# A change to a kernel

A Trainium2 kernel in raw Bass. Each change is traced through the code before it is run; then its result is given, and at the end why.

## The inputs

From the reference program:

~~~python
D_MODEL = 1024
BATCH = 1
SEQ = 512
DEPTH = 1
N_ATTN_HEADS = 8
ATTN_HEAD_DIM = 64
ATTN_WIDTH = N_ATTN_HEADS * ATTN_HEAD_DIM
N_REC_HEADS = 4
REC_HEAD_DIM = 128
REC_WIDTH = N_REC_HEADS * REC_HEAD_DIM
D_MIX = ATTN_WIDTH + REC_WIDTH
IN_COLS = 3 * ATTN_WIDTH + N_ATTN_HEADS + 4 * REC_WIDTH
SPLIT_POINTS = (ATTN_WIDTH, 2 * ATTN_WIDTH, 3 * ATTN_WIDTH,
                3 * ATTN_WIDTH + N_ATTN_HEADS,
                3 * ATTN_WIDTH + N_ATTN_HEADS + REC_WIDTH,
                3 * ATTN_WIDTH + N_ATTN_HEADS + 2 * REC_WIDTH,
                3 * ATTN_WIDTH + N_ATTN_HEADS + 3 * REC_WIDTH)
D_FF = 2816
CONV_WIDTH = 3
FOX_BLOCK = 128
HGRN_CHUNK = 64
LN_EPS = 1e-5
RMS_EPS = 1e-6
DEEPNORM_ALPHA = (2.0 * DEPTH) ** 0.25
DEEPNORM_BETA = (8.0 * DEPTH) ** -0.25
GRID_W = 64
CTX_LEN = 256
HEAD_DIM = 64
NA_HEADS = 8
NA_WIDTH = NA_HEADS * HEAD_DIM
NA_WIN_H = 8
NA_WIN_W = 16
HY_WIDTH = D_MODEL // 2
HY_ORDER = 2
HY_SHORT = 3
HY_EMB = 33
HY_FFN = 64
def setup_inputs(seed=0):
    out = dict(first_inputs(seed))
    for name, value in second_inputs(seed + 1).items():
        if name != "x":
            out[name + "_2"] = value
    return out
def setup_inputs(seed=0):
    import zlib
    import numpy as np
    out = dict(_drawn_inputs(seed))
    spreads = {}
    factors = {'fox_f_bias': 2.877,
     'fox_norm_g': 2.912,
     'hgrn_norm_g': 5.23,
     'conv_b': 8.0,
     'norm1_g_2': 6.816,
     'norm2_g_2': 32.992,
     'na_rpb_2': 64.0,
     'hy_conv_b_2': 3.938,
     'hy_sin_freq_2': 3.057,
     'final_g_2': 7.89}
    for name, (base, spread) in spreads.items():
        noise = np.random.default_rng([zlib.crc32(name.encode()), seed]).standard_normal(out[name].shape)
        drawn = base * np.exp(spread * noise) if base else spread * noise
        out[name] = __import__('jax').numpy.asarray(drawn.astype(out[name].dtype))
    for name, factor in factors.items():
        out[name] = (out[name] * factor).astype(out[name].dtype)
    return out
~~~

## The kernel

This version passes the check below. Parts that the changes do not touch are left out, as marked.

~~~python
from collections import deque
from contextlib import ExitStack
import numpy as np
import concourse.bass as bass
from concourse import mybir
F32 = mybir.dt.float32
F32R = mybir.dt.float32r
I32 = mybir.dt.int32
ALU = mybir.AluOpType
ACT = mybir.ActivationFunctionType
AX = mybir.AxisListType
P = 128
S = 512
D = 1024
# ... lines 15 to 20 left out
PCOLS = {}
# ... lines 22 to 27 left out
        PCOLS[name] = at
        at += n
    return at
NPC = _cols()
# ... lines 32 to 64 left out
        self.free = deque((t, list(free)) for t in tiles)
    def take(self):
        return self.free.popleft()
    def give(self, tile, *toks):
        self.free.append((tile, list(toks)))
def build(nc, ins, out, debug=None):
    ctx = ExitStack()
    with ctx:
        count = [0]
        def sb(name, shape, dt=F32, st=ctx):
            count[0] += 1
            return st.enter_context(nc.sbuf_tensor(f"{name}_{count[0]}", shape, dt))
        def sem(name):
            count[0] += 1
            return ctx.enter_context(nc.semaphore(f"{name}_{count[0]}"))
        def dram(name, shape):
            return nc.dram_tensor(name, shape, F32, kind="Internal").ap()
        PE, AC, VE, PO, SP = (Queue(sem(n)) for n in ("pe", "act", "dve", "pool", "sp"))
        def load(q, dst, src, *waits):
            s = sem("ld")
            return q.dma(lambda e: e.dma_start(dst, src), s, 16, *waits)
        stores = []
        def store(q, dst, src, *waits):
            t = load(q, dst, src, *waits)
            stores.append(t)
            return t
        def dump(name, ap, *toks):
            if debug and name in debug:
                store(PO, debug[name], ap, *toks)
        def bar():
            return [PE.last(), AC.last(), VE.last(), PO.last()]
        banks = Ring([ctx.enter_context(nc.psum_tensor(f"ps{i}", [P, 512], F32)) for i in range(8)])
        X = sb("X", [P, 4, D])
        NRAW, NHL = 3, 2
        raw = [sb("raw", [P, 2048]) for _ in range(NRAW)]
        whi = [sb("whi", [P, 2048], F32R) for _ in range(NHL)]
        wlo = [sb("wlo", [P, 2048], F32R) for _ in range(NHL)]
        pc = sb("pc", [P, NPC])
        ident = sb("ident", [P, P])
# ... lines 104 to 111 stand in the diff
            a = PCOLS[name] + i
            return pc[0:rows, a:a + 1]
        t_pc = load(SP, pc[:, :], ins["pc"])
        t_id = load(SP, ident[:, :], ins["ident"])
        t_tri = load(SP, tri[:, :], ins["tri"])
        t_ones = VE(lambda e: e.memset(onesf[:, :], 1.0))
        t_eps = [VE(lambda e: e.memset(eps[:, 0:1], 1e-5)), VE(lambda e: e.memset(eps[:, 1:2], 1e-6))]
        plan = []
        def plan_n(name, n, kind="w"):
            for i in range(n):
# ... lines 122 to 136 stand in the diff
        for j in range(2):
            plan.append(("w", ins["w_nao"][j]))
            plan.append(("w", ins["w_hyo"][j]))
        plan_n("w_out", 4)
        for j in range(11):
            plan.append(("w", ins["ffn_w1"][j]))
            plan.append(("w", ins["ffn_w3"][j]))
        plan_n("ffn_w2", 11)
        raw_sem = [sem(f"raw{i}") for i in range(NRAW)]
        raw_free = {i: [] for i in range(-NRAW, 0)}
        issued = [0]
        def pump():
            while issued[0] < len(plan) and issued[0] - NRAW in raw_free:
                i = issued[0]
                slot = i % NRAW
                src, dst = plan[i][1], raw[slot][:, :]
                SP.dma(lambda e, a=dst, b=src: e.dma_start(a, b), raw_sem[slot], 0, raw_free[i - NRAW])
                issued[0] += 1
        def raw_tok(i):
            return (raw_sem[i % NRAW], 16 * (i // NRAW + 1))
        conv_at = [i for i, p_ in enumerate(plan) if p_[0] == "w"]
        ada_at = deque(i for i, p_ in enumerate(plan) if p_[0] == "ada")
        converted = []
        w_done = {-2: [], -1: []}
        def convert():
            j = len(converted)
            i = conv_at[j]
            assert i < issued[0], (i, issued[0])
            r, h, l = raw[i % NRAW], whi[j % NHL], wlo[j % NHL]
            th = AC(lambda e: e.activation(h[:, :], r[:, :], ACT.Copy), raw_tok(i), w_done[j - NHL])
            tl = VE(lambda e: e.tensor_tensor(l[:, :], r[:, :], h[:, :].bitcast(F32), ALU.subtract),
                    raw_tok(i), th, w_done[j - NHL])
            converted.append((h, l, [th, tl]))
# ... lines 170 to 175 stand in the diff
                convert()
            if len(converted) == j + 1 and j + 1 < len(conv_at) and conv_at[j + 1] < issued[0]:
                convert()
            used[0] += 1
            return j, *converted[j]
        def weights_done(j, tok):
            w_done[j] = [tok]
        def ada_chunk():
            i = ada_at.popleft()
            assert i < issued[0]
            return i, raw[i % NRAW], raw_tok(i)
        def ada_done(i, *toks):
            raw_free[i] = list(toks)
            pump()
        pump()
        def split(src, hi, lo, *w):
            th = AC(lambda e: e.activation(hi, src, ACT.Copy), *w)
            tl = VE(lambda e: e.tensor_tensor(lo, src, hi.bitcast(F32), ALU.subtract), *w, th)
            return [th, tl]
# ... lines 195 to 198 left out
        def stats(x, n, *w):
# ... lines 200 to 202 left out
            for t in range(n):
                bs = small[:, 32 + 12 * t:44 + 12 * t]
                a = [VE(lambda e, t=t, c=c, bs=bs: e.bn_stats(bs[:, 6 * c:6 * c + 6], x[:, t, 512 * c:512 * c + 512]), *w)
                     for c in range(2)]
                toks.append(VE(lambda e, t=t, bs=bs: e.bn_aggr(mv[:, t, :], bs.rearrange("p (a b) -> p a b", a=2)), a))
            ts = AC(lambda e: e.activation(rs, mv[:, :, 1], ACT.Sqrt, bias=eps[:, 0:1]), toks, t_eps)
            tr = VE(lambda e: e.reciprocal(rs, rs), ts)
            return mv, rs, tr
        def layer_norm(x, *w):
            mv, rs, tr = stats(x, 4, *w)
            return [VE(lambda e, t=t: e.tensor_scalar(x[:, t, :], x[:, t, :], mv[:, t, 0:1], rs[:, t:t + 1],
                                                      ALU.subtract, ALU.mult), tr) for t in range(4)]
        def rms_rows(x, n, dst, *w):
# ... lines 216 to 219 left out
            tr = VE(lambda e: e.reciprocal(rs, rs), ts)
# ... lines 221 to 236 left out
        def tok_major(nk, rows, xt, ncol, evac, per=4):
            for cg in range(ncol):
                bs = [banks.take() for _ in rows]
                for kg in range(nk // per):
                    j, h, l, tw = weights()
                    for r, (xh, xl, t) in enumerate(rows):
                        b, free = bs[r]
                        def go(e, b=b, t=t, kg=kg, h=h, l=l, xh=xh, xl=xl):
                            for kk in range(per):
                                k = kg * per + kk
                                m = mm3(e, b[:, :], xh[:, k, P * t:P * t + P], xl[:, k, P * t:P * t + P],
                                        h[:, 512 * kk:512 * kk + 512], l[:, 512 * kk:512 * kk + 512],
                                        k == 0, k == nk - 1)
                            return m
# ... lines 251 to 254 left out
        def chan_tile(xh, xl, xt, h, l, tw, m, nk=8, width=256, n=S):
            b, free = banks.take()
            def go(e):
                for k in range(nk):
                    a = k * width + P * m
                    o = mm3(e, b[:, 0:n], h[:, a:a + P], l[:, a:a + P], xh[:, k, 0:n], xl[:, k, 0:n],
                            k == 0, k == nk - 1)
                return o
            return b, PE(go, xt, tw, free)
        def bcast_row(dst, name, i=0, *w):
            return load(PO, dst, bass.AP(ins[name].tensor, D * i, [[0, P], [1, dst.shape[-1]]]), *w)
# ... lines 266 to 268 left out
        def load_tables(st, *w):
            tabs, toks = [], []
            for i in range(2):
                j, h, l, tw = weights()
                th = sb("tabh", [P, 2048], F32R, st)
                tl = sb("tabl", [P, 2048], F32R, st)
# ... lines 275 to 280 left out
        def filters():
            st = ExitStack()
# ... lines 283 to 297 left out
            def sine(b, bias, dst, tp):
# ... lines 299 to 301 left out
                tb = t
# ... lines 303 to 311 left out
            th, tb = sine(b, pcol("hy_b1", 0, 64), hid[0], tp)
# ... lines 313 to 315 left out
            th, tb = sine(b, pcol("hy_b2", 0, 64), hid[1], tp)
# ... lines 317 to 323 left out
            for n in range(2):
                t_pm = []
                for t in range(4):
                    got = []
                    for dr in range(2):
                        b, free = banks.take()
                        col = (2 * dr + n) * 512
# ... lines 331 to 334 left out
                        tv = VE(lambda e, b=b, m=m, di=di: e.tensor_tensor(m[:, :], b[:, :], dec[:, di, :], ALU.mult),
                                tp, t_dec, mf)
                        banks.give(b, tv)
                        if dr == 0 and t == 0:
                            tv = VE(lambda e, m=m, n=n: e.tensor_tensor(m[0:1, :], m[0:1, :], hyb[:, 512 * n:512 * n + 512],
                                                                        ALU.add), tv, t_hyb)
                        got.append((m, tv))
                    (mf_, tf), (mb_, tb_) = got
                    both = []
                    for i, op in ((0, ALU.add), (1, ALU.subtract)):
                        s, sf = sd.take()
                        tq = PO(lambda e, s=s, op=op, a=mf_, c=mb_: e.tensor_tensor(s[:, :], a[:, :], c[:, :], op),
                                tf, tb_, sf)
                        both.append(tq)
                        sp = split(s[:, :], pm[2 * i][:, t, :], pm[2 * i + 1][:, t, :], tq, pm_free)
# ... lines 350 to 353 left out
                for f in range(4):
                    for (thh, tll), pi, slot in ((tc, 0, f), (ts_, 2, 4 + f)):
                        b, free = banks.take()
                        def go(e, b=b, thh=thh, tll=tll, pi=pi, f=f):
                            for t in range(4):
                                a = 512 * t + P * f
                                m = mm3(e, b[:, :], thh[:, a:a + P], tll[:, a:a + P], pm[pi][:, t, :], pm[pi + 1][:, t, :],
                                        t == 0, t == 3)
                            return m
                        tp = PE(go, t_tab, t_pm, free)
                        k, kf = ko.take()
                        tv = VE(lambda e, b=b, k=k: e.tensor_scalar(k[:, :], b[:, :], 2.0 / 1024, None, ALU.mult), tp, kf)
                        banks.give(b, tv)
                        t_kd[n][slot] = load(PO, kd[n, slot], k[:, :], tv)
                        ko.give(k, t_kd[n][slot])
                pm_free = [tp]
            st.close()
            return [t for r in t_kd for t in r]
        kd_all = filters()
        m1 = ExitStack()
# ... lines 374 to 379 stand in the diff
        tmpt = [sb("tmp", [P, 512], F32, xts) for _ in range(4)]
        b0 = bar() + kd_all
        t_bg = bcast_row(bcg[:, :], "rows", 0)
        t_bb = bcast_row(bcb[:, :], "rows", 1)
        t_ln = layer_norm(X, t_x)
        tmp = Ring(tmpt, *b0)
        t_xt, tpl = to_channels(X, 4, xh, xl, lambda k: pcol("ln_emb_g", k), lambda k: pcol("ln_emb_b", k), tmp, t_ln,
                                b0, t_pc)
        t_X = []
        for t in range(4):
            a = PO(lambda e, t=t: e.tensor_tensor(X[:, t, :], X[:, t, :], bcg[:, :], ALU.mult), tpl, t_bg)
            t_X.append(PO(lambda e, t=t: e.tensor_tensor(X[:, t, :], X[:, t, :], bcb[:, :], ALU.add), a, t_bb))
        dump("x1", X[:, :, :], t_X)
        def chan_group(evac, n=2):
            for c in range(n):
# ... lines 395 to 398 left out
                weights_done(j, PE.last())
        t_q = {}
        def act_to(dst, func, scale=1.0):
            def f(i, b, tp):
                t = AC(lambda e: e.activation(dst[:, i, :], b[:, :], func, scale=scale), tp, b0)
                t_q.setdefault(id(dst), []).append(t)
                return t
            return f
        def ve_to(dst):
            def f(i, b, tp):
                t = VE(lambda e: e.tensor_copy(dst[:, i, :], b[:, :]), tp, b0)
                t_q.setdefault(id(dst), []).append(t)
                return t
            return f
        chan_group(act_to(qr, ACT.Silu))
        tok_major(8, [(xh, xl, t) for t in range(4)], t_xt, 1, lambda t, cg, b, tp: banks.give(b, act_to(gr, ACT.Silu)(t, b, tp)))
        def log_sigmoid(b, rows, bias, dst, tp, kdst=None):
# ... lines 416 to 418 left out
            ta = AC(lambda e: e.activation(u, z, ACT.Abs), tz, uf)
            te = AC(lambda e: e.activation(u, u, ACT.Exp, scale=-1.0), ta)
            tl = AC(lambda e: e.activation(u, u, ACT.Ln, bias=1.0), te)
            td = VE(lambda e: e.scalar_tensor_tensor(out=dst, in0=z, scalar=0.0, in1=u, op0=ALU.min, op1=ALU.subtract),
                    tl, b0)
            tk = td
            if kdst is not None:
                t1 = VE(lambda e: e.tensor_scalar(z, z, -1.0, 0.0, ALU.mult, ALU.min), td)
                t2 = VE(lambda e: e.tensor_tensor(z, z, u, ALU.subtract), t1)
                tk = AC(lambda e: e.activation(kdst, z, ACT.Exp), t2, b0)
# ... lines 429 to 432 left out
        b, tp = chan_tile(xh, xl, t_xt, h, l, tw, 0)
# ... lines 434 to 436 left out
        tz, tf, _ = log_sigmoid(b, 8, pcol("fbias", 0, 8), lfa[:, :], tp)
        banks.give(b, tz)
        t8 = PO(lambda e: e.memset(ones5[:, :], 1.0), b0)
        tsc = VE(lambda e: e.tensor_tensor_scan(nca[:, :], ones5[0:8, :], lfa[:, :], 0.0, ALU.mult, ALU.add), tf, t8)
        t_nca = VE(lambda e: e.tensor_scalar(nca[:, :], nca[:, :], -1.0, None, ALU.mult), tsc)
        t_g, t_kr = [], []
        def gate(i, b, tp):
            tz, tf, tk = log_sigmoid(b, P, 0.0, gc[:, i, :], tp, kr[:, i, :])
            for c in range(4):
                a = slice(P * c, P * c + P)
                t_g.append(VE(lambda e, a=a: e.tensor_tensor_scan(gc[:, i, a], ones5[:, a], gc[:, i, a], 0.0,
                                                                  ALU.mult, ALU.add), tf, t8))
# ... lines 449 to 451 left out
        chan_group(act_to(qa, ACT.Copy, 0.125))
        chan_group(ve_to(ka))
        tok_major(8, [(xh, xl, t) for t in range(4)], t_xt, 1, lambda t, cg, b, tp: banks.give(b, ve_to(va)(t, b, tp)))
        tok_major(8, [(xh, xl, t) for t in range(4)], t_xt, 1, lambda t, cg, b, tp: banks.give(b, act_to(vr, ACT.Copy)(t, b, tp)))
        for n_, t_ in (("qr", qr), ("gr", gr), ("qa", qa), ("ka", ka), ("va", va), ("vr", vr)):
            dump(n_, t_[:, :, :], t_q[id(t_)])
# ... lines 458 to 463 stand in the diff
        dd = [sb("dd", [P, 1024], F32, hs) for _ in range(3)]
        xx = [sb("xx", [P, 1024], F32, hs) for _ in range(3)]
        sc = sb("sc", [P, 4, 512], F32, hs)
        b1 = bar()
        t_lvm = load(SP, lvm[:, :, :], ins["levels"], b1)
        gcf, krf, qrf = gc[:, :, :].rearrange("p a b -> p (a b)"), kr[:, :, :].rearrange("p a b -> p (a b)"), \
            qr[:, :, :].rearrange("p a b -> p (a b)")
        tq, tkr, tg = t_q[id(qr)], t_kr, t_g
        t_sc = []
        for hd in range(4):
            b, free = banks.take()
            def go(e, b=b, hd=hd):
                for c in range(4):
                    a = slice(P * c, P * c + P)
                    m = e.matmul(b[:, a], kr[:, hd, a], qr[:, hd, a], start=True, stop=True)
                return m
            tp = PE(go, tkr, tq, free)
            tv = VE(lambda e, b=b, hd=hd: e.tensor_tensor(
                sc[:, hd, :].rearrange("p (a b) -> p a b", a=4), b[:, :].rearrange("p (a b) -> p a b", a=4),
                ident[:, :].unsqueeze(1).broadcast_to([P, 4, P]), ALU.mult), tp, t_id, b1)
# ... lines 484 to 525 stand in the diff
        el = sb("el", [P, 16], F32, hs)
        gl = gcf.rearrange("p (n w) -> p n w", w=P)
        t_el = AC(lambda e: e.activation(el[:, :], gl[:, :, P - 1], ACT.Exp), tg, b1)
        t_qe, t_ke = [], []
        for hp in range(2):
            own = slice(1024 * hp, 1024 * hp + 1024)
            (d_, df), (x_, xf) = dring.take(), xring.take()
            te = AC(lambda e, d_=d_, own=own: e.activation(d_[:, :], gcf[:, own], ACT.Exp), tg, df)
            t1 = VE(lambda e, d_=d_, own=own: e.tensor_tensor(qrf[:, own], d_[:, :], qrf[:, own], ALU.mult),
                    te, tq, t_sc, PE.last())
            t_qe.append(t1)
            dring.give(d_, t1)
            g3 = gl[:, 8 * hp:8 * hp + 8, :]
            t1 = VE(lambda e, x_=x_, g3=g3: e.tensor_tensor(x_[:, :].rearrange("p (n w) -> p n w", w=P),
                                                            g3[:, :, P - 1:P].broadcast_to([P, 8, P]), g3, ALU.subtract),
                    tg, xf)
            te = AC(lambda e, x_=x_: e.activation(x_[:, :], x_[:, :], ACT.Exp), t1)
            t1 = VE(lambda e, x_=x_, own=own: e.tensor_tensor(krf[:, own], x_[:, :], krf[:, own], ALU.mult),
                    te, tkr, t_sc, PE.last(), PO.last())
            t_ke.append(t1)
            xring.give(x_, t1)
        qe, ke = qrf, krf
        t_kt = []
        for hd in range(4):
            b, free = banks.take()
            tp = PE(lambda e, b=b, hd=hd: [e.transpose(b[:, P * c:P * c + P], ke[:, 512 * hd + P * c:512 * hd + P * c + P],
                                                       ident[:, :]) for c in range(3)][-1], t_ke, free)
            tv = AC(lambda e, b=b, hd=hd: e.activation(kt[:, hd, :, :].rearrange("p a b -> p (a b)"), b[:, 0:384], ACT.Copy),
                    tp, b1)
            banks.give(b, tv)
            t_kt.append(tv)
# ... lines 557 to 560 left out
        for c in range(4):
            b, free = banks.take()
            def go(e, b=b, c=c):
                for hd in range(4):
                    a = slice(P * hd, P * hd + P)
                    m = e.matmul(b[:, a], sc[:, hd, P * c:P * c + P], vr[:, c, a], start=True, stop=(c == 0))
                    if c:
                        m = e.matmul(b[:, a], qe[:, 512 * hd + P * c:512 * hd + P * c + P], st8[:, hd, :],
                                     start=False, stop=True)
                return m
# ... lines 571 to 607 left out
        def attention(idx, scores, n, bias_ap, tbias, vblocks, tv_, hcol, dst, b_, done):
            mx, ng, sm, rc = (st4[:, idx, i:i + 1] for i in range(4))
            nb = n // P
            def one():
# ... lines 612 to 617 left out
                t2 = VE(lambda e: e.tensor_scalar(ng, mx, -1.0, None, ALU.mult), t1)
                t3 = AC(lambda e: e.activation(p_[:, 0:n], s_[:, 0:n], ACT.Exp, bias=ng, accum_out=sm), t2, pf, b_)
                sq.give(s_, t3)
                return p_, t3, t1
            def two(got):
                p_, t3, _ = got
# ... lines 624 to 632 left out
            def three(got):
                r_, t4, t6 = got
                bo, free = banks.take()
                def go(e):
                    for i in range(nb):
                        m = e.matmul(bo[:, 0:P], r_[:, P * i:P * i + P], vblocks[i], start=(i == 0), stop=(i == nb - 1))
                    return m
# ... lines 640 to 658 left out
        for hd in range(8):
            for t in range(4):
                def job(hd=hd, t=t):
                    ht, po, n = hd // 2, 64 * (hd % 2), P * (t + 1)
                    if t == 0:
                        n_, nf = ncb.take()
                        b, free = banks.take()
                        tp = PE(lambda e: e.matmul(b[:, :], sel[:, hd, :], nca[:, :], start=True, stop=True),
# ... lines 667 to 671 left out
                    def scores():
                        b, free = banks.take()
                        def go(e):
                            e.matmul(b[:, 0:n], qa[po:po + 64, ht, P * t:P * t + P], ka[po:po + 64, ht, 0:n],
                                     start=True, stop=False)
                            return e.matmul(b[:, P * t:n], ident[:, :], tri[:, :], start=False, stop=True)
                        return b, PE(go, tqa, tka, t_tri, free)
                    return attention(4 * hd + t, scores, n, n_[:, 0:n], tn,
                                     [va[:, i, P * ht:P * ht + P] for i in range(t + 1)], tva, po,
                                     oa[:, t, 64 * hd:64 * hd + 64], b2, t_oa)
                jobs.append(job)
# ... lines 683 to 688 stand in the diff
        ns = ExitStack()
        mh = sb("mh", [P, 8, S], F32R, ns)
        ml = sb("ml", [P, 8, S], F32R, ns)
        mt = Ring([sb("mt", [P, 512], F32, ns) for _ in range(2)])
        b3 = bar()
        msq = small[:, 112:160].rearrange("p (t h) -> p t h", t=4)
        toks = []
        for t in range(4):
            for o, q_, nh, m0 in ((oa, qa, 8, 0), (orr, ka, 4, 8)):
                ta = AC(lambda e, t=t, o=o, q_=q_: e.activation(q_[:, t, :], o[:, t, :], ACT.Square), t_oa, t_om, b3)
                toks.append(VE(lambda e, t=t, q_=q_, nh=nh, m0=m0: e.tensor_reduce(
                    msq[:, t, m0:m0 + nh], q_[:, t, :].rearrange("p (h d) -> p h d", h=nh), AX.X, ALU.add), ta))
        ta = AC(lambda e: e.activation(msq[:, :, 0:8], msq[:, :, 0:8], ACT.Sqrt, bias=eps[:, 1:2], scale=1.0 / 64), toks, t_eps)
        tb = AC(lambda e: e.activation(msq[:, :, 8:12], msq[:, :, 8:12], ACT.Sqrt, bias=eps[:, 1:2], scale=1.0 / P), toks, t_eps)
        tr = VE(lambda e: e.reciprocal(small[:, 112:160], small[:, 112:160]), ta, tb)
        t_m = []
        for t in range(4):
            for o, nh, dh, m0 in ((oa[:, t, :], 8, 64, 0), (orr[:, t, :], 4, P, 8)):
                tt = VE(lambda e, t=t, o=o, nh=nh, m0=m0, dh=dh: e.tensor_tensor(
                    o.rearrange("p (h d) -> p h d", h=nh), o.rearrange("p (h d) -> p h d", h=nh),
                    msq[:, t, m0:m0 + nh].unsqueeze(2).broadcast_to([P, nh, dh]), ALU.mult), tr)
                if m0:
                    tt = PO(lambda e, t=t, o=o: e.tensor_tensor(o, o, gr[:, t, :], ALU.mult), tt, tgr)
                t_m.append(tt)
        t_mt = []
        for k in range(8):
            b, free = banks.take()
            tp = PE(lambda e, b=b, k=k: [e.transpose(b[:, P * t:P * t + P], (oa if k < 4 else orr)[:, t, P * (k % 4):P * (k % 4) + P], ident[:, :])
# ... lines 717 to 724 left out
        def add_residual(t_in):
            got = [[None] * 2 for _ in range(4)]
            def f(t, cg, b, tp):
                tk = VE(lambda e: e.scalar_tensor_tensor(out=X[:, t, 512 * cg:512 * cg + 512],
                                                         in0=X[:, t, 512 * cg:512 * cg + 512], scalar=ALPHA, in1=b[:, :],
                                                         op0=ALU.mult, op1=ALU.add), tp, t_in)
                banks.give(b, tk)
                got[t][cg] = tk
            return f, got
        f, got = add_residual(t_X)
        tok_major(8, [(mh, ml, t) for t in range(4)], t_mt, 2, f)
# ... lines 736 to 808 stand in the diff
            parts = {}
            def part(k):
                (ah, al), af = ring.take()
                parts[k] = ah, al, split(act[:, k, :], ah[:, :], al[:, :], t_act[k], af)
            for k in range(3):
                part(k)
            for ch in range(NFF // 2):
                j, h, l, tw = weights()
                for kk in range(2):
                    k = 2 * ch + kk
                    ah, al, sp = parts[k]
                    def go(e, ah=ah, al=al, h=h, l=l, k=k, kk=kk, t=0):
                        for cg in range(2):
                            a = 1024 * kk + 512 * cg
                            m = mm3(e, bs[t][cg][0][:, :], ah[:, P * t:P * t + P], al[:, P * t:P * t + P],
                                    h[:, a:a + 512], l[:, a:a + 512], k == 0, k == NFF - 1)
                        return m
                    for t in range(4):
                        tp = PE(lambda e, go=go, t=t: go(e, t=t), sp, tw, [bs[t][c][1] for c in range(2)])
                        if k == NFF - 1:
                            for cg in range(2):
                                evac(t, cg, bs[t][cg][0], tp)
                    ring.give((ah, al), tp)
# ... lines 832 to 848 stand in the diff
        for t in range(4):
# ... lines 850 to 856 stand in the diff
            t = AC(lambda e: e.activation(y[:, :], b[:, :], ACT.Identity, bias=pcol(name + "_b", c),
                                          scale=pcol(name + "_w", n * w0 + c)), tp, yf, t_pc)
            for w, sh in more:
                o, i = (slice(sh, S), slice(0, S - sh)) if sh > 0 else (slice(0, S + sh), slice(-sh, S))
                t = VE(lambda e, w=w, o=o, i=i: e.scalar_tensor_tensor(
                    out=y[:, o], in0=b[:, i], scalar=pcol(name + "_w", n * w + c), in1=y[:, o],
                    op0=ALU.mult, op1=ALU.add), t)
            return t
        for j2 in range(11):
            held = []
            for part in range(2):
                j, h, l, tw = weights()
                for m in range(2):
                    c = 2 * j2 + m
                    b, tp = chan_tile(xh, xl, t_xt, h, l, tw, m)
                    y, yf = yt.take()
                    t = conv3(b, c + NFF * part, "conv", 2 * NFF, ((2, 0), (1, 1), (0, 2)), tp, yf, y)
                    banks.give(b, t)
                    if part == 0:
                        t = AC(lambda e, y=y: e.activation(y[:, :], y[:, :], ACT.Gelu), t)
                        held.append((y, t))
                    else:
                        ya, ta = held[m]
                        t = PO(lambda e, c=c, y=y, ya=ya, act=act: e.tensor_tensor(act[:, c, :], ya[:, :], y[:, :], ALU.mult),
                               t, ta, b4)
                        t_act[c] = t
# ... lines 883 to 890 stand in the diff
        f, got = add_residual(t_X)
        down(act, t_act, f, f1, [])
        f1.close()
        f0.close()
        dump("mod", mod[:, :], t_mod)
        q2 = ExitStack()
# ... lines 897 to 908 left out
        xr = sb("xr", [P, 4, D], F32, f3)
        b5 = bar() + t_gate
        tmp = Ring(tiles, b5)
        cx = xr[:, 0:2, :]
        t_c = load(AC, cx, ins["ctx"].rearrange("(t p) d -> p t d", p=P), b5)
        t_cn = rms_rows(cx, 2, xr[:, 2:4, :], t_c, b5)
        t_ct, tpc = to_channels(xr[:, 2:4, :], 2, ch, cl, lambda k: mod[:, 56 + k:57 + k], lambda k: mod[:, 16 + k:17 + k],
                                tmp, t_cn, b5, t_mod)
        t_ln = layer_norm(X, got, b5)
        t_X = []
        for t in range(4):
            a = VE(lambda e, t=t: e.tensor_tensor(X[:, t, :], X[:, t, :], bcg[:, :], ALU.mult), t_ln, t_bg)
            t_X.append(VE(lambda e, t=t: e.tensor_tensor(X[:, t, :], X[:, t, :], bcb[:, :], ALU.add), a, t_bb))
        dump("x3", X[:, :, :], t_X)
        t_xr = rms_rows(X, 4, xr, t_X, tpc, t_cn)
        t_xt, tpl = to_channels(xr, 4, xh, xl, lambda k: mod[:, 48 + k:49 + k], lambda k: mod[:, k:k + 1], tmp, t_xr,
# ... lines 925 to 928 left out
        SWAP = list(range(16, 32)) + list(range(16))
# ... lines 930 to 934 left out
        def rotary(i, b, tp, scale, dst, view):
# ... lines 936 to 939 left out
            t2 = VE(lambda e: e.stream_shuffle(c[:, :], a[:, :], SWAP), t1, cf)
            t3 = VE(lambda e: e.tensor_tensor(c[:, :], c[:, :], rope[:, 1, :], ALU.mult), t2, t_rope)
# ... lines 942 to 1001 left out
        for n_, t_, k_ in (("qn", qn, t_q2), ("qt", qt, t_q2), ("kr2", kr2, t_k2), ("kc", kc, t_kc), ("vc", vc, t_vc)):
# ... lines 1003 to 1042 left out
        for hd in range(8):
# ... lines 1044 to 1051 left out
                        def go(e):
                            keys = kr2[po:po + 64, ht, :].rearrange("p (r c) -> p r c", c=64)[:, :, KC0[t]:KC0[t] + 32]
                            e.matmul(b[:, 0:256].rearrange("p (r c) -> p r c", c=32), qt[po:po + 64, ht, P * t:P * t + P],
                                     keys, start=True, stop=True)
                            return e.matmul(b[:, 256:512], qn[po:po + 64, ht, P * t:P * t + P], kc[po:po + 64, ht, :],
                                            start=True, stop=True)
# ... lines 1058 to 1088 left out
        tq = Ring([sb("tq", [P, 512], F32, hy) for _ in range(8)], b7)
        t_z, t_x1 = [], []
        for src in range(2):
# ... lines 1092 to 1116 left out
                    def go(e, b=b, th=th, tl=tl, f=f):
                        for t in range(4):
                            a = 512 * t + P * f
                            m = mm3(e, b[:, :], th[:, a:a + P], tl[:, a:a + P], zh[:, t, :], zl[:, t, :], t == 0, t == 3)
                        return m
# ... lines 1122 to 1145 left out
                    def go(e, b=b, t=t):
                        for f in range(4):
                            a = 512 * f + P * t
                            mm3(e, b[:, :], ch_[:, a:a + P], cl_[:, a:a + P], yy[0][:, f, :], yy[1][:, f, :], f == 0, False)
                            m = mm3(e, b[:, :], sh_[:, a:a + P], sl_[:, a:a + P], yy[2][:, f, :], yy[3][:, f, :],
                                    False, f == 3)
                        return m
# ... lines 1153 to 1165 left out
                    def go(e, b=b, k=k):
                        for f in range(4):
                            a = slice(512 * f, 512 * f + 512)
                            c = slice(P * k, P * k + P)
                            mm3(e, b[:, :], yy[0][:, f, c], yy[1][:, f, c], ch_[:, a], cl_[:, a], f == 0, False)
                            m = mm3(e, b[:, :], yy[2][:, f, c], yy[3][:, f, c], sh_[:, a], sl_[:, a], False, f == 3)
                        return m
# ... lines 1173 to 1192 left out
        t_bg = bcast_row(bcg[:, :], "rows", 6, t_X) if False else load(
            PO, bcg[:, :], bass.AP(gated.tensor, 0, [[0, P], [1, D]]), t_gate, t_X)
# ... lines 1195 to 1238 left out
        f, got = gated_residual(t_X, t_bg)
# ... lines 1240 to 1244 left out
        f1 = ExitStack()
# ... lines 1246 to 1250 left out
        t_bg = load(PO, bcg[:, :], bass.AP(gated.tensor, D, [[0, P], [1, D]]), t_gate, b8)
        t_bb = bcast_row(bcb[:, :], "rows", 6, b8)
# ... lines 1253 to 1256 left out
        for j2 in range(11):
# ... lines 1258 to 1310 left out
def _col(v, rows=None):
# ... lines 1312 to 1315 left out
def constants():
# ... lines 1317 to 1329 left out
    L = 512
    tl = np.linspace(0.0, 1.0, L).astype(np.float32).astype(f64)
# ... lines 1332 to 1340 left out
    lv = np.zeros((P, 7, P), np.int32)
# ... lines 1342 to 1358 left out
    for v, (tb, kc0) in enumerate(((0, 0), (1, 8), (3, 32))):
        cq = 16 * tb + 15 - np.arange(P) % 16
        st = np.clip(cq - 8, 0, 48)
# ... lines 1362 to 1382 left out
    ba = a["b_ada_2"][0].reshape(6, D)
# ... lines 1384 to 1407 left out
    arrays, ins = {}, {}
# ... lines 1409 to 1411 left out
        ins[name] = nc.dram_tensor(f"in_{name}", a.shape, mybir.dt.from_np(a.dtype), kind="ExternalInput").ap()
# ... lines 1413 to 1416 left out
~~~

## The check

Each version is built for the chip and then run in the instruction-level simulator with its race detector on. The run must end, and the outputs must be finite and agree with the reference within bounds. A version can fail by a data race, a semaphore race, a deadlock, NaN or inf, wrong values, a read of memory that it has not written, or a refusal by the build. The simulator fills memory that was never written with NaN and refuses most reads of bytes that still belong to an earlier tile.

## Change 1, to the kernel above

~~~diff
--- before.py
+++ after.py
@@ -104,8 +104,9 @@
         tri = sb("tri", [P, P])
         onesf = sb("onesf", [P, P])
         eps = sb("eps", [P, 2])
-        bcg = sb("bcg", [P, D])
-        bcb = sb("bcb", [P, D])
+        cs = sb("cs", [P, 16])
+        bc = sb("bc", [P, 2 * D])
+        bcg, bcb = bc[:, 0:D], bc[:, D:2 * D]
         mod = sb("mod", [P, 64])
         small = sb("small", [P, 256])
         def pcol(name, i=0, rows=P):
@@ -122,15 +123,9 @@
                 plan.append((kind, ins[name][i]))
         plan_n("dftf", 2)
         plan_n("w_in", 15)
+        plan_n("ada", 24, "ada")
         plan_n("w_o", 4)
-        ada = [("ada", ins["ada"][i]) for i in range(24)]
-        for j in range(11):
-            plan.append(("w", ins["w_up"][2 * j]))
-            plan.append(ada.pop(0))
-            plan.append(("w", ins["w_up"][2 * j + 1]))
-            plan.append(ada.pop(0))
-            if j < 2:
-                plan.append(ada.pop(0))
+        plan_n("w_up", 22)
         plan_n("w_down", 11)
         plan_n("w_in2", 20)
         plan_n("dfts", 2)
@@ -170,6 +165,10 @@
             raw_free[i] = [th, tl]
             pump()
         used = [0]
+        def ahead():
+            j = len(converted)
+            if j <= used[0] + 1 and j < len(conv_at) and conv_at[j] < issued[0] and j - NHL in w_done:
+                convert()
         def weights():
             j = used[0]
             if len(converted) == j:
@@ -374,6 +373,7 @@
         wide = [sb(n, [P, 4, 512], F32, m1) for n in ("qr", "kr", "gc", "vr", "gr", "qa", "ka", "va")]
         qr, kr, gc, vr, gr, qa, ka, va = wide
         nca = sb("nca", [8, S], F32, m1)
+        row = sb("row", [1, D], F32, m1)
         xts = ExitStack()
         xh = sb("xh", [P, 8, S], F32R, xts)
         xl = sb("xl", [P, 8, S], F32R, xts)
@@ -458,6 +458,77 @@
         dump("gc", gc[:, :, :], t_g)
         dump("kr", kr[:, :, :], t_kr)
         xts.close()
+        gated = dram("gated", [2, D])
+        t_mod, t_gate = [], []
+        t_cs = AC(lambda e: e.activation(cs[:, :], pc[:, PCOLS["c"]:PCOLS["c"] + 16], ACT.Silu), t_pc)
+        def adaln(st, w):
+            acc = bc
+            acc2 = sb("acc2", [P, 2048], F32, st)
+            ta, tb = [w, t_X], w
+            tl = load(PO, row[:, :], ins["b_ada_gates"][0:1, :], w)
+            for a in range(24):
+                g, k = divmod(a, 8)
+                i, r, tr = ada_chunk()
+                def step(dst, col, k=k, r=r):
+                    if k == 0:
+                        return lambda e: e.tensor_scalar(dst[:, :], r[:, :], col, None, ALU.mult)
+                    return lambda e: e.scalar_tensor_tensor(out=dst[:, :], in0=r[:, :], scalar=col, in1=dst[:, :],
+                                                            op0=ALU.mult, op1=ALU.add)
+                ta = VE(step(acc, cs[:, k:k + 1]), tr, t_cs, ta)
+                if g == 0:
+                    tb = VE(step(acc2, cs[:, 8 + k:9 + k]), tr, t_cs, tb)
+                ada_done(i, ta, tb)
+                yield
+                if k == 7:
+                    b, free = banks.take()
+                    def cols(e, b=b, g=g):
+                        for n, src in ((16, acc), (16, acc2)) if g == 0 else ((8, acc),):
+                            o = 16 if src is acc2 else 0
+                            c0 = 1024 if g == 1 else 0
+                            for i in range(n):
+                                m = e.matmul(b[:, o + i:o + i + 1], src[:, c0 + P * i:c0 + P * i + P], onesf[:, 0:1],
+                                             start=True, stop=True)
+                        return m
+                    tp = PE(cols, ta, tb, free, t_ones)
+                    ba = PCOLS["b_ada"]
+                    if g == 0:
+                        t1 = [VE(lambda e, b=b, o=o: e.tensor_tensor(mod[:, o:o + 16], b[:, o:o + 16], pc[:, ba:ba + 16],
+                                                                     ALU.add), tp, t_pc) for o in (0, 16)]
+                        banks.give(b, t1)
+                        n1 = PCOLS["norm1_g"]
+                        t2 = [VE(lambda e, o=o: e.scalar_tensor_tensor(
+                            out=mod[:, 48 + o // 2:56 + o // 2], in0=mod[:, o + 8:o + 16], scalar=1.0,
+                            in1=pc[:, n1:n1 + 8], op0=ALU.add, op1=ALU.mult), t1) for o in (0, 16)]
+                        t_mod.extend(t1 + t2)
+                    elif g == 1:
+                        t1 = VE(lambda e, b=b: e.tensor_tensor(mod[:, 32:40], b[:, 0:8], pc[:, ba + 24:ba + 32], ALU.add), tp)
+                        banks.give(b, t1)
+                        t_mod.append(t1)
+                    else:
+                        n2 = PCOLS["norm2_g"]
+                        t1 = VE(lambda e, b=b: e.tensor_tensor(mod[:, 40:48], b[:, 0:8], pc[:, ba + 32:ba + 40], ALU.add), tp)
+                        banks.give(b, t1)
+                        t_mod.append(VE(lambda e: e.scalar_tensor_tensor(
+                            out=mod[:, 40:48], in0=mod[:, 40:48], scalar=1.0, in1=pc[:, n2:n2 + 8],
+                            op0=ALU.add, op1=ALU.mult), t1))
+                    if g:
+                        t3 = []
+                        for h in range(2):
+                            b, free = banks.take()
+                            c0 = 512 * h + (1024 if g == 2 else 0)
+                            tp = PE(lambda e, b=b, c0=c0: e.matmul(b[0:1, :], onesf[:, 0:1], acc[:, c0:c0 + 512],
+                                                                   start=True, stop=True), ta, free)
+                            t3.append(VE(lambda e, b=b, h=h: e.tensor_tensor(row[0:1, 512 * h:512 * h + 512], b[0:1, :],
+                                                                             row[0:1, 512 * h:512 * h + 512], ALU.add),
+                                         tp, tl))
+                            banks.give(b, t3[-1])
+                        t_row = load(PO, gated[g - 1:g, :], row[:, :], t3)
+                        t_gate.append(t_row)
+                        if g == 1:
+                            tl = load(PO, row[:, :], ins["b_ada_gates"][1:2, :], t_row)
+                    ta = tb = tp
+            t_gate.append(tp)
+            yield
         oa, orr = kr, vr
         hs = ExitStack()
         lvm = sb("lvm", [P, 7, P], I32, hs)
@@ -484,42 +555,60 @@
             banks.give(b, tv)
             t_sc.append(tv)
         dring, xring = Ring(dd, b1), Ring(xx, b1)
+        ada_steps = adaln(hs, b1)
+        stages = []
         for lv in range(7):
             w = 1 << lv
             nb = 1024 // (2 * w)
             for hp in range(2):
                 def halves(ap, w=w):
                     return ap.rearrange("p (n s w) -> p n s w", s=2, w=w)
-                own = slice(1024 * hp, 1024 * hp + 1024)
-                g_, q_, k_ = halves(gcf[:, own]), halves(qrf[:, own]), halves(krf[:, own])
-                (dt_, df), (xt_, xf) = dring.take(), xring.take()
-                d_, x_ = halves(dt_[:, :]), halves(xt_[:, :])
-                anchor = g_[:, :, 0, w - 1:w].broadcast_to([P, nb, w])
-                ta = VE(lambda e, d_=d_, g_=g_, an=anchor: e.tensor_tensor(d_[:, :, 1, :], g_[:, :, 1, :], an, ALU.subtract),
-                        tg, df)
-                tb = PO(lambda e, d_=d_, g_=g_, an=anchor: e.tensor_tensor(d_[:, :, 0, :], an, g_[:, :, 0, :], ALU.subtract),
-                        tg, df)
-                te = AC(lambda e, d=dt_: e.activation(d[:, :], d[:, :], ACT.Exp), ta, tb)
-                t1 = VE(lambda e, d_=d_, x_=x_, q_=q_: e.tensor_tensor(x_[:, :, 1, :], d_[:, :, 1, :], q_[:, :, 1, :],
-                                                                       ALU.mult), te, xf, tq)
-                t2 = PO(lambda e, d_=d_, x_=x_, k_=k_: e.tensor_tensor(x_[:, :, 0, :], d_[:, :, 0, :], k_[:, :, 0, :],
-                                                                       ALU.mult), te, xf, tkr)
-                dring.give(dt_, t1, t2)
-                for hd in (2 * hp, 2 * hp + 1):
-                    b, free = banks.take()
-                    def go(e, b=b, hd=hd, x=xt_):
-                        for c in range(4):
-                            a = slice(512 * (hd % 2) + P * c, 512 * (hd % 2) + P * c + P)
-                            m = e.matmul(b[:, P * c:P * c + P], x[:, a], x[:, a], start=True, stop=True)
-                        return m
-                    tp = PE(go, t1, t2, free)
-                    tv = VE(lambda e, b=b, hd=hd, lv=lv: e.copy_predicated(
-                        sc[:, hd, :].rearrange("p (a b) -> p a b", a=4),
-                        lvm[:, lv, :].unsqueeze(1).broadcast_to([P, 4, P]),
-                        b[:, :].rearrange("p (a b) -> p a b", a=4)), tp, t_lvm, t_sc[hd])
-                    banks.give(b, tv)
-                    t_sc[hd] = tv
-                xring.give(xt_, tp)
+                def decay(hp=hp, halves=halves, w=w, nb=nb):
+                    g_ = halves(gcf[:, 1024 * hp:1024 * hp + 1024])
+                    dt_, df = dring.take()
+                    d_ = halves(dt_[:, :])
+                    anchor = g_[:, :, 0, w - 1:w].broadcast_to([P, nb, w])
+                    ta = VE(lambda e: e.tensor_tensor(d_[:, :, 1, :], g_[:, :, 1, :], anchor, ALU.subtract), tg, df)
+                    tb = PO(lambda e: e.tensor_tensor(d_[:, :, 0, :], anchor, g_[:, :, 0, :], ALU.subtract), tg, df)
+                    return dt_, AC(lambda e: e.activation(dt_[:, :], dt_[:, :], ACT.Exp), ta, tb)
+                def products(got, hp=hp, halves=halves):
+                    dt_, te = got
+                    own = slice(1024 * hp, 1024 * hp + 1024)
+                    q_, k_, d_ = halves(qrf[:, own]), halves(krf[:, own]), halves(dt_[:, :])
+                    xt_, xf = xring.take()
+                    x_ = halves(xt_[:, :])
+                    t1 = VE(lambda e: e.tensor_tensor(x_[:, :, 1, :], d_[:, :, 1, :], q_[:, :, 1, :], ALU.mult), te, xf, tq)
+                    t2 = PO(lambda e: e.tensor_tensor(x_[:, :, 0, :], d_[:, :, 0, :], k_[:, :, 0, :], ALU.mult), te, xf, tkr)
+                    dring.give(dt_, t1, t2)
+                    bs = []
+                    for i in range(2):
+                        b, free = banks.take()
+                        def go(e, b=b, i=i):
+                            for c in range(4):
+                                a = slice(512 * i + P * c, 512 * i + P * c + P)
+                                m = e.matmul(b[:, P * c:P * c + P], xt_[:, a], xt_[:, a], start=True, stop=True)
+                            return m
+                        bs.append((b, PE(go, t1, t2, free)))
+                    xring.give(xt_, bs[1][1])
+                    return bs
+                def select(bs, hp=hp, lv=lv):
+                    for i, (b, tp) in enumerate(bs):
+                        hd = 2 * hp + i
+                        t_sc[hd] = VE(lambda e, b=b, hd=hd: e.copy_predicated(
+                            sc[:, hd, :].rearrange("p (a b) -> p a b", a=4),
+                            lvm[:, lv, :].unsqueeze(1).broadcast_to([P, 4, P]),
+                            b[:, :].rearrange("p (a b) -> p a b", a=4)), tp, t_lvm, t_sc[hd])
+                        banks.give(b, t_sc[hd])
+                stages.append((decay, products, select))
+        got_d, got_p = {}, {}
+        for i in range(len(stages) + 2):
+            if i < len(stages):
+                got_d[i] = stages[i][0]()
+            if 0 <= i - 1 < len(stages):
+                got_p[i - 1] = stages[i - 1][1](got_d[i - 1])
+            if i >= 2:
+                stages[i - 2][2](got_p[i - 2])
+            next(ada_steps)
         dump("sc", sc[:, :, :], t_sc)
         kt = sb("kt", [P, 4, 3, P], F32, hs)
         st8 = sb("st8", [P, 4, P], F32, hs)
@@ -683,6 +772,7 @@
         def after(i, t1):
             if i % 4 == 3:
                 ncb.give(held_n[i // 4][0], t1)
+            next(ada_steps, None)
         pipeline(jobs, after)
         dump("oatt", oa[:, :, :], t_oa)
         fs.close()
@@ -736,73 +826,6 @@
         dump("xmix", X[:, :, :], got)
         ns.close()
         m1.close()
-        def adaln():
-            acc = sb("acc", [P, 2048], F32, f1)
-            acc2 = sb("acc2", [P, 2048], F32, f1)
-            cs = sb("cs", [P, 16], F32, f1)
-            row = sb("row", [1, D], F32, f1)
-            t_cs = AC(lambda e: e.activation(cs[:, :], pc[:, PCOLS["c"]:PCOLS["c"] + 16], ACT.Silu), t_pc, b4)
-            ta, tb, t_row = b4, b4, b4
-            for a in range(24):
-                g, k = divmod(a, 8)
-                i, r, tr = ada_chunk()
-                def step(dst, col, k=k, r=r):
-                    if k == 0:
-                        return lambda e: e.tensor_scalar(dst[:, :], r[:, :], col, None, ALU.mult)
-                    return lambda e: e.scalar_tensor_tensor(out=dst[:, :], in0=r[:, :], scalar=col, in1=dst[:, :],
-                                                            op0=ALU.mult, op1=ALU.add)
-                ta = VE(step(acc, cs[:, k:k + 1]), tr, t_cs, ta)
-                if g == 0:
-                    tb = VE(step(acc2, cs[:, 8 + k:9 + k]), tr, t_cs, tb)
-                ada_done(i, ta, tb)
-                if k == 7:
-                    b, free = banks.take()
-                    def cols(e, b=b, g=g):
-                        for n, src in ((16, acc), (16, acc2)) if g == 0 else ((8, acc),):
-                            o = 16 if src is acc2 else 0
-                            c0 = 1024 if g == 1 else 0
-                            for i in range(n):
-                                m = e.matmul(b[:, o + i:o + i + 1], src[:, c0 + P * i:c0 + P * i + P], onesf[:, 0:1],
-                                             start=True, stop=True)
-                        return m
-                    tp = PE(cols, ta, tb, free, t_ones)
-                    bc = PCOLS["b_ada"]
-                    if g == 0:
-                        t1 = [VE(lambda e, b=b, o=o: e.tensor_tensor(mod[:, o:o + 16], b[:, o:o + 16], pc[:, bc:bc + 16],
-                                                                     ALU.add), tp, t_pc) for o in (0, 16)]
-                        banks.give(b, t1)
-                        n1 = PCOLS["norm1_g"]
-                        t2 = [VE(lambda e, o=o: e.scalar_tensor_tensor(
-                            out=mod[:, 48 + o // 2:56 + o // 2], in0=mod[:, o + 8:o + 16], scalar=1.0,
-                            in1=pc[:, n1:n1 + 8], op0=ALU.add, op1=ALU.mult), t1) for o in (0, 16)]
-                        t_mod.extend(t1 + t2)
-                    elif g == 1:
-                        t1 = VE(lambda e, b=b: e.tensor_tensor(mod[:, 32:40], b[:, 0:8], pc[:, bc + 24:bc + 32], ALU.add), tp)
-                        banks.give(b, t1)
-                        t_mod.append(t1)
-                    else:
-                        n2 = PCOLS["norm2_g"]
-                        t1 = VE(lambda e, b=b: e.tensor_tensor(mod[:, 40:48], b[:, 0:8], pc[:, bc + 32:bc + 40], ALU.add), tp)
-                        banks.give(b, t1)
-                        t_mod.append(VE(lambda e: e.scalar_tensor_tensor(
-                            out=mod[:, 40:48], in0=mod[:, 40:48], scalar=1.0, in1=pc[:, n2:n2 + 8],
-                            op0=ALU.add, op1=ALU.mult), t1))
-                    if g:
-                        tl = load(PO, row[:, :], ins["b_ada_gates"][g - 1:g, :], t_row)
-                        t3 = []
-                        for h in range(2):
-                            b, free = banks.take()
-                            c0 = 512 * h + (1024 if g == 2 else 0)
-                            tp = PE(lambda e, b=b, c0=c0: e.matmul(b[0:1, :], onesf[:, 0:1], acc[:, c0:c0 + 512],
-                                                                   start=True, stop=True), ta, free)
-                            t3.append(VE(lambda e, b=b, h=h: e.tensor_tensor(row[0:1, 512 * h:512 * h + 512], b[0:1, :],
-                                                                             row[0:1, 512 * h:512 * h + 512], ALU.add),
-                                         tp, tl))
-                            banks.give(b, t3[-1])
-                        t_row = load(PO, gated[g - 1:g, :], row[:, :], t3)
-                        t_gate.append(t_row)
-                    ta = tb = tp
-                yield
         def down(act, t_act, evac, st, bw):
             ring = Ring([(sb("ah", [P, S], F32R, st), sb("al", [P, S], F32R, st)) for _ in range(3)], bw)
             bs = [[banks.take() for _ in range(2)] for _ in range(4)]
@@ -832,17 +855,15 @@
                     if k + 3 < NFF:
                         part(k + 3)
                 weights_done(j, tp)
-        gated = dram("gated", [2, D])
-        t_mod, t_gate = [], []
         f0 = ExitStack()
         act = sb("act", [P, NFF, S], F32, f0)
         f1 = ExitStack()
         xh = sb("xh", [P, 8, S], F32R, f1)
         xl = sb("xl", [P, 8, S], F32R, f1)
-        b4 = bar()
+        b4 = bar() + t_gate
         yt = Ring([sb("yt", [P, S], F32, f1) for _ in range(6)], b4)
-        t_bg = bcast_row(bcg[:, :], "rows", 2, t_X)
-        t_bb = bcast_row(bcb[:, :], "rows", 3, t_X)
+        t_bg = bcast_row(bcg[:, :], "rows", 2, t_X, t_gate)
+        t_bb = bcast_row(bcb[:, :], "rows", 3, t_X, t_gate)
         t_ln = layer_norm(X, got)
         t_xt, tpl = to_channels(X, 4, xh, xl, lambda k: pcol("ln_mix_g", k), lambda k: pcol("ln_mix_b", k), yt, t_ln, b4)
         t_X = []
@@ -850,7 +871,6 @@
             a = PO(lambda e, t=t: e.tensor_tensor(X[:, t, :], X[:, t, :], bcg[:, :], ALU.mult), tpl, t_bg)
             t_X.append(PO(lambda e, t=t: e.tensor_tensor(X[:, t, :], X[:, t, :], bcb[:, :], ALU.add), a, t_bb))
         dump("x2", X[:, :, :], t_X)
-        ada_steps = adaln()
         t_act = [None] * NFF
         def conv3(b, c, name, n, taps, tp, yf, y):
             (w0, _), *more = taps
@@ -883,8 +903,6 @@
                         yt.give(ya, t)
                         yt.give(y, t)
                 weights_done(j, PE.last())
-                for _ in range(2 if part and j2 < 2 else 1):
-                    next(ada_steps)
         dump("act", act[:, :, :], t_act)
         t_bg = bcast_row(bcg[:, :], "rows", 4, t_X)
         t_bb = bcast_row(bcb[:, :], "rows", 5, t_X)
~~~

### Trace

1. The diff, hunk by hunk.
- `bcg`, `bcb` become halves of one `bc` [P, 2*D]; `cs` [P,16] becomes permanent.
- The plan puts 24 `ada` chunks after `w_in`, then `w_o`, then 22 plain `w_up`.
- `ahead()` is added.
- `row` [1, D] goes into `m1`.
- `adaln(st, w)` moves before the level loop. Its accumulator is `bc`, `acc2` sits in `hs`, and its first `row` load comes early.
- The level loop becomes three stages over 14 items, with `next(ada_steps)` each trip.
- `after` also calls `next(ada_steps, None)`.
- The old `adaln`, its creation and its calls in the FFN loop go.
- `b4`, `t_bg` and `t_bb` gain `t_gate`.

2. Plan and raw slots. Entries 0-1 are `dftf`, 2-16 `w_in`, 17-40 `ada`, 41-44 `w_o`, 45-66 `w_up`. Uses before `hs`: qr 2, gr 2, forget gate 1, kr gate 2 and qa, ka, va, vr 2 each, which is 15 and matches `w_in`. After converting entry 16, `pump` has issued up to 19, so `issued` is 20. The prefetch test sees `conv_at[17]` = 41 < 20 as false and skips. The first `ada_chunk` pops 17, and 17 < 20 holds. `ada_done(17)` issues 20. A middle trip, a=12, pops 29 with `issued` 32. The last pops 40, and `ada_done(40)` issues 43. `weights()` for `w_o` then converts 41 < 44. The assertions hold.

3. Raw semaphores. Entry 17 is slot 2 with wait 16*(5+1)=96; entry 20 is the same slot with wait 112. Can entry 20's increments meet the 96 wait? DMA 20 waits on `raw_free[17] = [ta, tb]`, both VE steps that waited for 96. For g≥1, `tb` is a stale PE token and `ta` is the real reader. Each slot has one DMA in flight.

4. Generator count. There are 24 yields in the loop plus one at the end. The level loop runs 14+2 = 16 trips and the attention has 32 jobs. Call 1 does a=0; call 8 does a=7; call 9 runs the g=0 column matmuls, then a=8. Call 16 does a=15. Call 17, in attention, runs the g=1 tail and a=16. Call 25 runs the g=2 tail and `t_gate.append(tp)`. Later calls return None. With 32 `after` calls the generator finishes, provided `pipeline` (left out) calls `after` once per job.

5. Lifetime of `acc2`. It is allocated at call 1, inside `hs`, before `kt` and `st8`, so stack order holds. Its first write waits `tb = w` = `b1`, taken after every `xts` reader was issued. Its last reader is `cols` at call 9, and no later call touches it. `hs` closes after call 16. The `b2` definition is left out; any bar taken there includes PE work later than that read.

6. `bc` as accumulator. Its prior readers are the PO multiplies and adds of the embedding layer norm. The first step waits `[w, t_X]`, and `t_X` at call 1 is still that first list; each add waited on its multiply. This nests lists no deeper than `Ring(dd, b1)`. Between groups, `ta = tb = tp`, where `tp` is the last matmul emitted on PE. Is the earlier `cols` read covered by it? The Trainium skill's TensorE page says MATMULs start and complete in program order, so yes. The next overwrite, `t_bg`/`t_bb` with rows 2 and 3, waits `t_gate`, which holds the final `tp`.

7. `row`. The load waits `b1`. Are the filter phase's DMAs out of its bytes finished? `b0` holds `kd_all`, and ops after it on the engines waited `b0` before `b1`. For g=1, VE adds wait `tp, tl`, the store waits `t3`, and the second load waits `t_row`. For g=2 the adds wait the new `tl`. `m1.close()` frees `row` while the last store may run; `b4 = bar() + t_gate` includes it. The first user of those bytes is the new `act`/`xh`/`yt` set, and `act`'s write waits `b4`. `xh` is written through `to_channels(..., b4)`.

8. Level stages. At trip i: `decay(i)` takes one `dd`, `products(i-1)` gives one back, so at most two of three are out. Trip 3 retakes the first with its `t1, t2` tokens. `xx` is given back inside `products` with the second PE token, which also covers the first in PE order. Selects stay in order: stage 2·lv+hp updates `t_sc[2hp]`, `t_sc[2hp+1]` after the previous level. Last trips: i=14 does products 13 and select 12; i=15 does select 13. `halves`, `w`, `nb`, `hp` and `lv` are bound by default; the rest are locals of each call.

9. Banks. Two are taken per `products`, and two stages are held before a select returns one pair, so four. `adaln` takes one and gives it, then one at a time for the row halves. Five of eight at most. In attention, the printed stages take banks as needed; part of their returns are left out. Every ada bank is returned with its VE reader in the same call, so the occupancy between calls is unchanged.

10. Accumulation bits. `cols` issues single start/stop matmuls at distinct columns of one bank, with nothing accumulating across them. The `tri` bias accumulation is one PE closure in its own bank. No second group enters it.

11. Q and K overwrites after the levels. `qrf` waits `t_sc, PE.last()`; `krf` also `PO.last()`. Every `t2` feeds a PE matmul that feeds a final `t_sc`, so the delayed selects still cover the reads.

12. Later waits. `mod` is read with `t_mod`; `gated` is read with `t_gate`, and both lists exist earlier now. `cs` is written by ACT after `t_pc`, and the steps wait `t_cs`. The cols matmuls wait `t_ones`. `ahead` is never called in printed lines. The removed FFN calls take no wait that the `w_up` loop needs: its 22 `weights()` match 22 plan entries.

13. Space, in bytes per partition. X 16384, raw 24576, whi/wlo 32768, ident/tri/onesf 1536, eps 8, cs 64, bc 8192, mod 256, small 1024: 84808. `m1`: 65536 + 2048 + 4096 = 71680. `hs`: lvm 3584, dd 12288, xx 12288, sc 8192, acc2 8192, kt 6144, st8 2048, el 64: 52800. Sum 209288, against about 208 KiB (about 212,800): about 3,500 remain for `pc` and unseen tiles. `pc` would need over 870 columns to fill that. Its printed names (conv 3·44+44, biases, norms, c 16) come to a few hundred. The exact `NPC`, and whether lines 557-560 or 571-607 allocate, cannot be read. No overflow is shown, but this is tight. The `xts` and `fs` phases also carry `row`'s 4096 extra and cannot be totalled.

14. Weighing. No printed line shows an unordered access, a reused semaphore count or a wait on later work. The riskiest new access is the accumulator in `bc`, closed by `[w, t_X]` at the front and by `t_gate` with the final `tp` at the back. The remaining doubt is SBUF space in `hs`, `xts` and `fs`. The forecast is that the version passes.

Verdict before the run: it passes the check (chance of passing: 80 in 100).

### Result

The version passed the check.

## Why change 1 passed

A near version failed with a data race:

~~~text
RaceCondition: Single-core race (core 0)
WRITE(xl_137) without proper synchronization with prior op READ(row_88) that updates ld_130 to 16, but this WRITE only waited on ld_130 >= 0. The prior op is SDMA packets on SWDGE queue 0 (qPoolDynamic) engines 0,1,2,3,4,5,6,7,8,9,10,11,12,13,14,15 (#21 on engine 0).
Prior Instruction I-12735 :  PL DMACopy wait:S[dve_3]>=303 out=[dt.float32@gated_set+1024:[[64, 16], [1, 1], [1, 64]]] in=[dt.float32@row_88_set:[[1024, 1], [64, 16], [1, 64]]] queue=qPoolDynamic mode=Copy oob_is_err=True cce_op=AluOpType.bypass single_packet=False ant_dge_precooked=False  update:S[ld_130]+=16
[cut]
~~~

From that version to this one:

~~~diff
--- before.py
+++ after.py
@@ -861,5 +861,5 @@
         xh = sb("xh", [P, 8, S], F32R, f1)
         xl = sb("xl", [P, 8, S], F32R, f1)
-        b4 = bar()
+        b4 = bar() + t_gate
         yt = Ring([sb("yt", [P, S], F32, f1) for _ in range(6)], b4)
         t_bg = bcast_row(bcg[:, :], "rows", 2, t_X, t_gate)
~~~

The weakest point is the end of `row`'s life. It now lives in `m1`, and its last reader is a DMA: `t_row = load(PO, gated[g - 1:g, :], row[:, :], t3)` for g = 2. `m1.close()` frees the bytes.

By the printed sizes `row` starts 67584 bytes into `m1`. The next tiles from that base are `act` (45056 bytes), `xh` (16384) and `xl` (61440 to 77824), so `row` lies inside `xl`, assuming stacked allocation. The near version's message names this pair: the DMA reads `row_88` and writes `gated_set+1024`, and `xl_137` is overwritten having waited only `ld_130 >= 0`.

There `b4 = bar()` held only the queues' last tokens, and by the message these gave no wait on the DMA's own semaphore. `t_bg` did wait for `t_gate`, but it guards `bcg` and the multiplies of `X`, not the writes of `xl`. In this version `b4 = bar() + t_gate` reaches `xl` through `to_channels(..., b4)`, and `t_gate` contains both `t_row` tokens.

The deciding rule comes from the message and is supported by the Trainium skill's page on DMA: bytes that a DMA reads may be overwritten only once the writer is ordered after that read, which its full completion increment proves. The accumulator in `bc` is closed separately, by `ta = [w, t_X]` at the start and the final `tp` in `t_gate`.

On a chip. No chip run of this version is shown, and a pass in the simulator leaves that open.

The trace in hindsight. The forecast was right. Step 7 decided it: it saw that `row` is freed "while the last store may run" and that `t_gate` in `b4` holds the store.

Step 7 is false in "The first user of those bytes is the new `act`/`xh`/`yt` set": the message names `xl`, and the sizes agree.

Step 9's "Five of eight at most" is loose. `next(ada_steps)` runs after the select, with two banks held, so it reaches three; the level loop's peak is four.

Step 14 ranked `bc` as riskiest, while the near run shows `row` was.

The pass settles the space doubt of step 13 as far as the build goes, and the call count of step 4. Both had rested on left-out lines, as had step 5's `b2`.

To carry over. When a tile that a DMA still reads moves to a scope that closes earlier, check that the writers of the tiles laid over it wait on that DMA's own completion token; in this kernel `bar()` alone did not supply it.
